# A change to a kernel

A Trainium2 kernel in Tile for eight cores. Each change is traced through the code before it is run; then its result is given, and at the end why.

## The inputs

From the reference program:

~~~python
D_MODEL = 1024
BATCH = 1
SEQ = 256
DEPTH = 2
HEAD_DIM = 64
RET_HEADS = 4
RET_DIM = RET_HEADS * HEAD_DIM
SSD_HEADS = 8
SSD_HEAD_DIM = 64
SSD_INNER = SSD_HEADS * SSD_HEAD_DIM
SSD_GROUPS = 2
SSD_STATE = 64
SSD_CONV = 4
SSD_CONV_DIM = SSD_INNER + 2 * SSD_GROUPS * SSD_STATE
SB_HEADS = 4
SB_DIM = SB_HEADS * HEAD_DIM
D_MIX = RET_DIM + SSD_INNER + SB_DIM
IN_SPLITS = (RET_DIM, RET_DIM, RET_DIM, RET_DIM, SSD_INNER, SSD_CONV_DIM, SSD_HEADS, SB_DIM, SB_DIM, SB_DIM)
D_IN = 4 * RET_DIM + SSD_INNER + SSD_CONV_DIM + SSD_HEADS + 3 * SB_DIM
CHUNK = 128
Q_BLOCK = 128
D_FF = 3584
N_EXPERTS = 8
TOP_K = 2
ROPE_BASE = 10000.0
EPS = 1e-6
N_DENSE = (DEPTH + 1) // 2
N_MOE = DEPTH // 2
kernel_name = 'hybrid_retention_ssd_stickbreaking_moe'
_drawn_inputs = setup_float32
def setup_float32(seed: int = 0) -> dict:
    key = jax.random.key(0)
    ks = jax.random.split(key, 20)
    f32 = jnp.float32
    nrm = lambda k, shape, fan: jax.random.normal(k, shape, f32) * (fan ** -0.5)
    gain = lambda k, shape: 1.0 + 0.02 * jax.random.normal(k, shape, f32)
    dt = jnp.exp(jax.random.uniform(ks[6], (DEPTH, SSD_HEADS), f32) * (math.log(0.1) - math.log(0.001)) + math.log(0.001))
    return {
        'x': jax.random.normal(ks[0], (BATCH, SEQ, D_MODEL), f32),
        'norm1_w': gain(ks[1], (DEPTH, D_MODEL)),
        'w_in': nrm(ks[2], (DEPTH, D_MODEL, D_IN), D_MODEL),
        'ret_norm_w': gain(ks[3], (DEPTH, RET_DIM)),
        'ssd_conv_w': nrm(ks[4], (DEPTH, SSD_CONV, SSD_CONV_DIM), SSD_CONV),
        'ssd_conv_b': 0.01 * jax.random.normal(ks[5], (DEPTH, SSD_CONV_DIM), f32),
        'ssd_dt_bias': dt + jnp.log(-jnp.expm1(-dt)),
        'ssd_a_log': jnp.log(jax.random.uniform(ks[7], (DEPTH, SSD_HEADS), f32, 1.0, 16.0)),
        'ssd_d': gain(ks[8], (DEPTH, SSD_HEADS)),
        'ssd_norm_w': gain(ks[9], (DEPTH, SSD_INNER)),
        'w_out': nrm(ks[10], (DEPTH, D_MIX, D_MODEL), D_MIX),
        'norm2_w': gain(ks[11], (DEPTH, D_MODEL)),
        'ffn_w_gate': nrm(ks[12], (N_DENSE, D_MODEL, D_FF), D_MODEL),
        'ffn_w_up': nrm(ks[13], (N_DENSE, D_MODEL, D_FF), D_MODEL),
        'ffn_w_down': nrm(ks[14], (N_DENSE, D_FF, D_MODEL), D_FF),
        'moe_router': nrm(ks[15], (N_MOE, D_MODEL, N_EXPERTS), D_MODEL),
        'moe_w_gate': nrm(ks[16], (N_MOE, N_EXPERTS, D_MODEL, D_FF), D_MODEL),
        'moe_w_up': nrm(ks[17], (N_MOE, N_EXPERTS, D_MODEL, D_FF), D_MODEL),
        'moe_w_down': nrm(ks[18], (N_MOE, N_EXPERTS, D_FF, D_MODEL), D_FF),
        'final_norm_w': gain(ks[19], (D_MODEL,)),
    }
def setup_float32(seed=0):
    import zlib
    import numpy as np
    out = dict(_drawn_inputs(seed))
    spreads = {}
    factors = {'ret_norm_w': 3.046, 'ssd_conv_b': 3.13, 'ssd_d': 3.156, 'final_norm_w': 2.837}
    for name, (base, spread) in spreads.items():
        noise = np.random.default_rng([zlib.crc32(name.encode()), seed]).standard_normal(out[name].shape)
        drawn = base * np.exp(spread * noise) if base else spread * noise
        out[name] = jnp.asarray(drawn.astype(out[name].dtype))
    for name, factor in factors.items():
        out[name] = (out[name] * factor).astype(out[name].dtype)
    return out
def setup_inputs():
    return {k: jnp.asarray(v).astype(jnp.bfloat16) for k, v in setup_float32(0).items()}
~~~

## The kernel

This version passes the check below. Parts that the changes do not touch are left out, as marked.

~~~python
import ml_dtypes
import numpy as np
import concourse.bass as bass
from concourse import mybir
AF = mybir.ActivationFunctionType
OP = mybir.AluOpType
AX = mybir.AxisListType
BF = mybir.dt.bfloat16
F32 = mybir.dt.float32
I32 = mybir.dt.int32
EIGHT = ("core_a", "core_b", "hbm")
EPS = 1e-6
NEG = -1e30
CAP = 128
NBUF = 14
EXPLN = "natural_log_exp_and_others"
SILU = "silu_and_others"
def input_shard_spec():
    return {
        "norm2_w": (None, EIGHT),
        "ret_norm_w": (None, ("core_a", "core_b")),
        "ssd_dt_bias": (None, EIGHT),
# ... lines 23 to 60 left out
def kernel(tc, ins, outs):
# ... lines 62 to 71 left out
    with tc.sbuf_pool(name="cst", bufs=1) as cst, tc.sbuf_pool(name="wbig", bufs=1) as wb, \
            tc.sbuf_pool(name="wk", bufs=1) as wk, tc.psum_pool(name="ps", bufs=1) as pp:
        TAGS = {"A": 4, "B": 2, "C": 1, "W": 1}
        cyc = [0]
        def ps(cols=512, dt=F32, tag=None):
            if tag is None:
                tag = "AAAABBC"[cyc[0] % 7]
                cyc[0] += 1
            return pp.tile([128, cols], dt, name="ps" + tag, tag=tag, bufs=TAGS[tag])
        def wt(shape, dt, name, tag=None, bufs=1):
            return wk.tile(shape, dt, name=name, tag=tag or name, bufs=bufs)
        def cs(shape, dt, name, tag=None):
            return cst.tile(shape, dt, name=name, tag=tag or name, bufs=1)
        def PRE(name):
            tc.keep_in_program_order(nc.scalar.preload_act_table_set(name))
# ... lines 87 to 96 left out
        WD = [[], []]
        trig = cs([128, 256], F32, "trig")
        half_ = 2312 * blk + 64 * hq
        def load_win(l):
            src = w_in[l].rearrange("(k p) e -> p k e", p=128)
            wa = wb.tile([128, 2, 8, 256], BF, name=f"wa_{l}", tag="wbuf", bufs=NBUF)
            wc = wb.tile([128, 4096], BF, name=f"wc_{l}", tag="wbuf", bufs=NBUF)
# ... lines 104 to 107 left out
            def ld(dst, src_):
                rec(e.dma_start(out=dst, in_=src_))
# ... lines 110 to 124 left out
            for a in (128, 0):
                nc.gpsimd.tensor_copy(wqk[:, :, a + 64:a + 96], wqk[:, :, a + 32:a + 64])
                nc.gpsimd.tensor_copy(wqk[:, :, a + 96:a + 128], wqk[:, :, a:a + 32])
            return w1, wqk, wv
        st_ = cs([64, 128], BF, "st_")
        nc.gpsimd.memset(st_[:], 0.0)
        cvw, cvb = ins["ssd_conv_w"], ins["ssd_conv_b"]
        sc_b = cs([128, 3, 2], BF, "sc_b")
        for k, nm in enumerate(("ssd_dt_bias", "ssd_a_log", "ssd_d")):
            nc.gpsimd.dma_start(out=sc_b[:, k, :], in_=ins[nm][:, :].rearrange("l o -> (l o)").partition_broadcast(128))
        CV = ((64, 23, 64 * pid), (0, 23, 640 + 64 * grp), (0, 13, 512 + 64 * grp))
        for (c0, r0, off) in CV:
            nc.gpsimd.dma_start(out=st_[r0 + 8:r0 + 10, c0:c0 + 64], in_=cvb[:, bass.ds(off, 64)])
        W = [load_win(0)]
        ident = cs([128, 128], F32, "ident")
        identb, iotab = idb[:, 0:128], idb[:, 128:256]
        ownb, lgam, dbias, kscale, rneg, vmean = pct[:, 0:8], pct[:, 8:9], pct[:, 9:10], pct[:, 10:11], pct[:, 11:12], pct[:, 13:14]
        nones = cs([128, 128], BF, "nones")
        nc.gpsimd.memset(nones[:], -1.0)
        onesb = cs([128, 128], BF, "onesb")
        nc.gpsimd.memset(onesb[:], 1.0)
        epsb = cs([128, 1], F32, "epsb")
        nc.vector.memset(epsb[:], EPS)
# ... lines 148 to 153 left out
        WOD = [[], []]
        def load_wout(l):
            wo = cs([128, 8, 128], BF, f"wo_{l}")
            s = ins["w_out"][l]
            WOD[l].append(nc.sync.dma_start(out=wo[64:128, :, :], in_=s[256:768, :].rearrange("(r p) d -> p r d", p=64)))
            WOD[l].append(nc.sync.dma_start(out=wo[0:64, 0:4, :], in_=s[0:256, :].rearrange("(r p) d -> p r d", p=64)))
            WOD[l].append(nc.sync.dma_start(out=wo[0:64, 4:8, :], in_=s[768:1024, :].rearrange("(r p) d -> p r d", p=64)))
            return wo
        def load_gu(tag, src, cols):
            t = wb.tile([128, 8, 512], BF, name=tag, tag="wbuf", bufs=NBUF)
            s = src.rearrange("(k p) f -> p k f", p=128)
            for hf in range(2):
                PF.append(nc.sync.dma_start(out=t[:, 4 * hf:4 * hf + 4, 0:cols], in_=s[:, 4 * hf:4 * hf + 4, 0:cols]))
            return t
        def load_dn(src, rows):
            t = wb.tile([128, 4, 1024], BF, name="wd", tag="wbuf", bufs=NBUF)
            nf = rows // 128
            for hf in range(2):
                a, b = 2 * hf, min(2 * hf + 2, nf)
                if b > a:
                    PF.append(nc.sync.dma_start(out=t[:, a:b, :], in_=src[a * 128:b * 128, :].rearrange("(f p) d -> p f d", p=128)))
            if rows % 128:
                PF.append(nc.sync.dma_start(out=t[0:rows % 128, nf, :], in_=src[nf * 128:rows, :]))
            return t
# ... lines 178 to 182 left out
        WO = [load_wout(0)]
        PF = []
        FG = load_gu("wg", ins["ffn_w_gate"][0], 448)
        nc.sync.dma_start(out=FG[:, :, 448:512], in_=ins["ffn_w_up"][0].rearrange("(k p) f -> p k f", p=128)[:, :, 384:448])
        FU = load_gu("wu", ins["ffn_w_up"][0], 384)
        FD0 = len(PF)
        FD = load_dn(ins["ffn_w_down"][0], 448)
        FD1 = len(PF)
        WO.append(load_wout(1))
        MG, MU, MD = [], [], []
# ... lines 193 to 205 left out
        SYNC = mybir.DependencyInfo(mybir.DependencyClass.Sync, mybir.DependencyReason.DATA)
        nxt = [FD1]
        def gate(dmas, ins_):
            for d in dmas:
                tc.add_manual_dep(d.ins, ins_.ins.name, SYNC, reason="load window")
        def window(n, ins_):
            gate(PF[nxt[0]:nxt[0] + n], ins_)
            nxt[0] += n
        pw = ps(tag="W")
        wmt = cs([128, 512], BF, "wmt")
        nc.vector.memset(wmt[:], 0.0)
        def warm(n):
            for _ in range(n):
                i = nc.tensor.matmul(pw[:, 0:512], lhsT=identb, rhs=wmt[:], start=True, stop=True)
                tc.keep_in_program_order(i)
        def pow_rstd(out, in_):
            nc.scalar.activation(out, in_, AF.Ln, bias=epsb[0:out.shape[0], :])
            nc.scalar.activation(out, out, AF.Exp, scale=-0.5)
        def bcast(rstd, n, tag, ptag=None):
            p = ps(tag=ptag)
            for i in range(n):
                nc.tensor.matmul(p[:, i * 128:(i + 1) * 128], lhsT=rstd[:, i:i + 1].to_broadcast([128, 128]),
                                 rhs=ident[:], start=True, stop=True)
            sb = wt([128, n * 128], F32, tag)
            nc.scalar.copy(sb[:], p[:, 0:n * 128])
            return sb
        def sigm(e, x):
            nc.scalar.activation(e, x, AF.Exp, scale=-1.0)
            nc.scalar.activation(e, e, AF.Ln, bias=1.0)
            nc.scalar.activation(e, e, AF.Exp, scale=-1.0)
        S1, S2 = [], []
        for l in range(2):
# ... lines 238 to 242 left out
        def exchange(out_t, in_t, a2a=False):
            kw = {"rearrange": "R p S f -> S p R f"} if a2a else {"repeat": "R p f -> S p R f"}
            xn_[0] += 1
            with tc.collective(replica_groups=G8, shared_outs=[out_t], sems=1, stream=f"x{xn_[0]}") as cc:
                (r,) = cc.sems
                inc = cc.remote_dma_broadcast_einops(out_t, in_t, remote_sem=r, **kw)
                cc.wait_inc(r, inc, acquire=[out_t])
        def stats(gat, c0, n):
            v = gat[:, :, c0:c0 + 4].bitcast(F32)
            ss = wt([128, 2], F32, f"ss{n}")
            nc.vector.tensor_reduce(out=ss[:], in_=v.rearrange("p r b -> p b r"), op=OP.add, axis=AX.X)
            rs = wt([128, 2], F32, f"rs{n}")
            pow_rstd(rs[:], ss[:])
            return rs
        def ssq_pay(sq, scale_col, lo, hi, dst, ptag=None):
            p = ps(tag=ptag)
            for b in range(2):
                nc.tensor.matmul(p[:, b:b + 1], lhsT=sq[lo:hi, b * 128:(b + 1) * 128], rhs=scale_col[lo:hi, :], start=True, stop=True)
            return nc.vector.tensor_copy(dst, p[:, 0:2])
        rs0 = wt([128, 2], F32, "rs0")
        ms0 = wt([128, 2], F32, "ms0")
        junk = wt([128, 1024], BF, "junk", "J2")
        n1f = cs([128, 8], F32, "n1f")
        xT0 = wt([128, 8, 260], BF, "xT0", "E2")
        with tc.manual_schedule(engines={mybir.EngineType.PE, mybir.EngineType.DVE, mybir.EngineType.Activation}):
            for _ in range(8):
                nc.tensor.matmul(pw[:, 0:512], lhsT=wmt[:, 0:128], rhs=wmt[:], start=True, stop=True)
            pn1 = ps(1024, BF)
            nc.tensor.transpose(pn1[:, 0:8], stn[:, :], identb[0:8, 0:8])
            nc.vector.tensor_copy(n1f[:], pn1[:, 0:8])
            nc.scalar.activation(junk[:], xtok[:, 0, :], AF.Square, scale=1.0 / 32, accum_out=ms0[:, 0:1])
            nc.scalar.activation(junk[:], xtok[:, 1, :], AF.Square, scale=1.0 / 32, accum_out=ms0[:, 1:2])
            for k in (0, 1, 2, 6, 3, 4, 7, 5):
                p = ps(1024, BF)
                for b in range(2):
                    nc.tensor.transpose(p[:, b * 128:(b + 1) * 128], xtok[:, b, k * 128:(k + 1) * 128], identb)
                if k < 6:
                    nc.vector.tensor_scalar(out=xT0[:, k, 0:256], in0=p[:, 0:256], scalar1=n1f[:, k:k + 1], scalar2=None, op0=OP.mult)
                else:
                    nc.scalar.mul(xT0[:, k, 0:256], p[:, 0:256], n1f[:, k:k + 1])
            for _ in range(4):
                nc.tensor.matmul(pw[:, 0:512], lhsT=identb, rhs=wmt[:], start=True, stop=True)
            pow_rstd(rs0[:], ms0[:])
            nc.scalar.copy(ident[:], identb)
        pidx = cs([128, 1], F32, "pidx")
        iota = cs([128, 128], F32, "iota")
        far = wt([128, 256], F32, "far", "t0")
        dec = cs([128, 384], F32, "dec")
        dbias2 = pct[:, 12:13]
        triu2b = cs([128, 256], BF, "triu2b")
        triub = triu2b[:, 0:128]
        lowb = cs([128, 128], BF, "lowb")
        lnegb = cs([128, 128], BF, "lnegb")
        striub = cs([128, 128], BF, "striub")
        negtri = cs([128, 128], BF, "negtri")
        sbm = cs([128, 384], BF, "sbm")
        kkm = cs([128, 128], F32, "kkm")
        ee = cs([128, 512], F32, "ee")
        def cmp(e, out, op, mul=1.0):
            e.tensor_scalar(out=out, in0=iota[:], scalar1=pidx[:, 0:1], scalar2=mul, op0=op, op1=OP.mult)
        nc.vector.tensor_copy(pidx[:], idb[:, 256:257])
        nc.vector.tensor_copy(iota[:], iotab)
        nc.vector.tensor_scalar(out=triu2b[:].rearrange("p (q t) -> p q t", q=2), in0=iota[:].rearrange("p (o t) -> p o t", o=1).to_broadcast([128, 2, 128]),
                                scalar1=pidx[:, 0:1], scalar2=None, op0=OP.is_ge)
        cmp(nc.vector, lowb[:], OP.is_lt)
        cmp(nc.vector, lnegb[:], OP.is_lt, NEG)
        kkh = cs([128, 64], BF, "kkh")
        nc.vector.tensor_tensor(out=kkh[:], in0=identb[:, 0:64], in1=identb[:, 64:128], op=OP.add)
        nc.vector.tensor_scalar(out=kkm[:].rearrange("p (q t) -> p q t", q=2), in0=kkh[:].rearrange("p (o t) -> p o t", o=1).to_broadcast([128, 2, 64]),
                                scalar1=kscale, scalar2=None, op0=OP.mult)
        cmp(nc.gpsimd, far[:, 0:128], OP.is_lt, 1e30)
        nc.gpsimd.tensor_scalar(out=far[:, 128:256], in0=iota[:], scalar1=pidx[:, 0:1], scalar2=128.0, op0=OP.subtract, op1=OP.add)
        nc.gpsimd.tensor_tensor(out=far[:, 0:128], in0=far[:, 0:128], in1=far[:, 128:256], op=OP.add)
        cmp(nc.gpsimd, sbm[:, 0:128], OP.is_le, NEG)
        nc.gpsimd.tensor_scalar(out=sbm[:, 0:128], in0=sbm[:, 0:128], scalar1=rneg, scalar2=None, op0=OP.min)
        nc.gpsimd.tensor_scalar(out=sbm[:, 128:256], in0=iota[:], scalar1=0.0, scalar2=rneg, op0=OP.mult, op1=OP.add)
        nc.gpsimd.tensor_copy(sbm[:, 256:384], sbm[:, 0:128])
        nc.gpsimd.memset(ee[64:128, 256:512], 0.0)
        cmp(nc.gpsimd, negtri[:], OP.is_le, -1.0)
        def decay():
            nc.scalar.activation(dec[:, 0:128], far[:, 0:128], AF.Exp, scale=lgam, bias=dbias2[:, 0:1])
            nc.scalar.activation(dec[:, 128:256], far[:, 128:256], AF.Exp, scale=lgam, bias=dbias)
            nc.gpsimd.tensor_copy(dec[:, 256:384], dec[:, 0:128])
            cmp(nc.gpsimd, striub[:], OP.is_gt)
        prm = cs([128, 64], F32, "prm")
        prl = cs([128, 5], F32, "prl")
        n1o, n2o, hw = prl[:, 0:1], prl[:, 1:3], prl[:, 3:5]
        sc = cs([128, 3, 2], F32, "sc")
        aneg = cs([128, 2], F32, "aneg")
        ncb1 = cs([128, 2, 2], F32, "ncb1")
        xres = wt([128, 256], F32, "xres")
        dg1 = [cs([64, 4, 64], BF, f"dg1_{l}") for l in range(2)]
        dg2 = [cs([128, 4, 128], BF, f"dg2_{l}") for l in range(2)]
        dgd = [cs([128, 64], BF, f"dgd_{l}") for l in range(2)]
        def conv_rows():
            pprm = ps(1024, BF, tag="B")
            nc.tensor.transpose(pprm[:, 0:64], st_[:, :], identb[0:64, 0:64])
            nc.vector.tensor_copy(prm[:], pprm[:, 0:64])
            for k in range(4):
                nc.vector.tensor_scalar(out=dg1[0][:, k, :], in0=identb[0:64, 0:64], scalar1=prm[0:64, 13 + k:14 + k], scalar2=None, op0=OP.mult)
        def conv_diag():
            for k in range(4):
                nc.scalar.mul(dg2[0][:, k, :], identb, prm[:, 23 + k:24 + k])
        def conv_rest():
            nc.vector.tensor_scalar(out=dgd[0][64:128, :], in0=identb[64:128, 64:128], scalar1=sc[64:128, 2, 0:1], scalar2=None, op0=OP.mult)
            nc.vector.tensor_scalar(out=ncb1[:, 0, :], in0=prm[:, 21:23], scalar1=-1.0, scalar2=None, op0=OP.mult)
            nc.vector.tensor_scalar(out=ncb1[:, 1, :], in0=prm[:, 31:33], scalar1=-1.0, scalar2=None, op0=OP.mult)
        def own_x():
            for b in range(2):
                nc.tensor.matmul(pw[:, 128 + b * 128:256 + b * 128], lhsT=xtok[:, b, bass.ds(128 * pid, 128)], rhs=identb, start=True, stop=True)
            return nc.scalar.copy, (xres[:], pw[:, 128:384])
        def late_params():
            nc.tensor.matmul(pw[:, 0:5], lhsT=stl[0:5, :], rhs=identb[0:5, 0:5], start=True, stop=True)
        def mixer(l, xT, rs, xres):
            w1, wqk, wv = W[l]
            V, A, T, G = nc.vector, nc.scalar, nc.tensor, nc.gpsimd
            mm = dict(skip_group_check=True)
            def proj(wt_, c0, m=128, tag=None):
                p = ps(tag=tag)
                for k in range(8):
                    T.matmul(p[0:m, 0:256], lhsT=wt_[:, k, c0:c0 + m], rhs=xT[:, k, 0:256], start=(k == 0), stop=(k == 7))
                return p
            s2, s1 = S2[l], S1[l]
            zr = wt([128, 256], F32, "zr")
            dtr = wt([128, 2], F32, "dtr")
            dtm = wt([128, 2], F32, "dtm")
            dt_ = wt([128, 2], F32, "dt_")
            a_ = wt([128, 2], F32, "a_")
# ... lines 371 to 375 left out
            lt = wt([128, 384], F32, "lt")
            trb = wt([128, 256], F32, "trb")
            kb = wt([128, 256], F32, "kb")
            qa = wt([128, 256], F32, "qa")
            kk = wt([128, 256], F32, "kk")
            st = wt([128, 384], F32, "st")
            e2, e1 = ee[:, 0:256], ee[0:64, 256:512]
            ez = wt([128, 256], F32, "ez")
            cx = wt([128, 256], BF, "cx")
            bs = wt([64, 256], BF, "bs")
            xdt = wt([128, 2, 64], BF, "xdt")
            mt = wt([128, 384], BF, "mt")
            gy = wt([128, 256], F32, "gy")
            sqs = wt([128, 256], BF, "sqs")
            zm = wt([128, 384], F32, "zm")
            sp = wt([128, 384], BF, "sp")
# ... lines 392 to 397 left out
            pay = pay32[:].bitcast(BF)
            b2, b1 = prm[:, 31 + l:32 + l], prm[0:64, 21 + l:22 + l]
            def scores(p, start):
                T.matmul(p[:, 0:256], lhsT=kk[:, 0:128], rhs=qa[:], start=start, stop=True, **mm)
                T.matmul(p[:, 256:384], lhsT=kk[:, 128:256], rhs=qa[:, 128:256], start=False, stop=True, **mm)
            def weigh(p, v, w, lo=0, first=True):
                T.matmul(p[lo:lo + 64, 0:256], lhsT=v[:, 0, :], rhs=w[:, 0:256], start=first, stop=False, **mm)
                T.matmul(p[lo:lo + 64, 128:256], lhsT=v[:, 1, :], rhs=w[:, 256:384], start=False, stop=True, **mm)
            with tc.manual_schedule(engines={mybir.EngineType.PE, mybir.EngineType.DVE, mybir.EngineType.Activation}):
                pv = ps(tag="C")
                for b in range(2):
                    for k in range(8):
                        T.matmul(pv[:, b * 65:(b + 1) * 65], lhsT=xT[:, k, b * 128:(b + 1) * 128], rhs=wv[:, k, 0:65], start=(k == 0), stop=(k == 7))
                if l == 0:
                    conv_rows()
                    conv_diag()
                pvv = pv[:, 0:130].rearrange("p (b c) -> p b c", b=2)
                V.tensor_tensor(out=dtr[:], in0=pvv[:, :, 64], in1=rs[:], op=OP.mult)
                if l == 0:
                    V.tensor_copy(sc[:], sc_b[:])
                    A.activation(aneg[:], sc[:, 1, :], AF.Exp)
                    V.tensor_scalar(out=aneg[:], in0=aneg[:], scalar1=-1.0, scalar2=None, op0=OP.mult)
                V.tensor_scalar(out=dtr[:], in0=dtr[:], scalar1=sc[:, 0, l:l + 1], scalar2=None, op0=OP.add)
                V.scalar_tensor_tensor(out=dtm[:], in0=dtr[:], scalar=-1.0, in1=dtr[:], op0=OP.mult, op1=OP.min)
                A.activation(dtm[:], dtm[:], AF.Exp)
                A.activation(dtm[:], dtm[:], AF.Ln, bias=1.0)
                if l:
                    rb = bcast(rs, 2, "rb", "A")
                g2 = proj(w1, 128, tag="A")
                if l == 0:
                    rb = bcast(rs, 2, "rb", "A")
                V.tensor_reduce(out=vm[:], in_=pvv[:, :, 0:64], op=OP.add, axis=AX.X)
                V.tensor_scalar(out=vm[:], in0=vm[:], scalar1=vmean, scalar2=None, op0=OP.mult)
                V.scalar_tensor_tensor(out=dt_[:], in0=dtr[:], scalar=0.0, in1=dtm[:], op0=OP.max, op1=OP.add)
                V.tensor_scalar(out=a_[:], in0=dt_[:], scalar1=aneg[:, l:l + 1], scalar2=None, op0=OP.mult)
                V.tensor_copy(ah[:, 0, :], a_[:])
                V.tensor_tensor(out=ah[:, 1, :], in0=a_[:], in1=ah[:, 0, :], op=OP.subtract)
                g1 = proj(wv, 128, 64, tag="A")
                V.tensor_tensor(out=s2[:, 3:259], in0=g2[:, 0:256], in1=rb[:], op=OP.mult)
                V.tensor_tensor(out=s1[:, 3:259], in0=g1[0:64, 0:256], in1=rb[0:64, :], op=OP.mult)
                pa = ps(tag="B")
                T.matmul(pa[:, 0:128], lhsT=identb, rhs=lnegb[:], start=True, stop=False, **mm)
                T.matmul(pa[:, 256:384], lhsT=identb, rhs=lnegb[:], start=False, stop=False, **mm)
                for q in range(2):
                    T.matmul(pa[:, 0:128], lhsT=ah[:, q, 0:1].to_broadcast([128, 128]), rhs=triub, start=False, stop=(q == 1), **mm)
                    T.matmul(pa[:, 128:384], lhsT=ah[:, q, 1:2].to_broadcast([128, 128]), rhs=triu2b[:], start=False, stop=(q == 1), **mm)
                    T.matmul(pa[:, 384:386], lhsT=triub, rhs=ah[:, q, :], start=False, stop=(q == 1), **mm)
                    T.matmul(pa[:, 386:387], lhsT=lowb[:], rhs=ah[:, q, 0:1], start=False, stop=(q == 1), **mm)
                V.tensor_scalar(out=nacs[:, 0:2], in0=pa[:, 384:386], scalar1=-1.0, scalar2=None, op0=OP.mult)
                V.tensor_copy(nacs[:, 2:3], pa[:, 386:387])
                A.activation(lt[:, 0:128], pa[:, 0:128], AF.Exp, bias=nacs[:, 0:1])
                A.activation(lt[:, 128:256], pa[:, 128:256], AF.Exp, bias=nacs[:, 2:3])
                A.activation(lt[:, 256:384], pa[:, 256:384], AF.Exp, bias=nacs[:, 1:2])
                if l == 0:
                    conv_rest()
                pc2 = ps(tag="B")
                for k in range(4):
                    T.matmul(pc2[:, 0:256], lhsT=dg2[l][:, k, :], rhs=s2[:, k:k + 256], start=(k == 0), stop=(k == 3))
                for k in range(4):
                    T.matmul(pc2[0:64, 256:512], lhsT=dg1[l][:, k, :], rhs=s1[:, k:k + 256], start=(k == 0), stop=(k == 3))
                g5 = proj(wqk, 128, tag="A")
                V.tensor_tensor(out=trb[:], in0=trig[:], in1=rb[:], op=OP.mult)
                V.tensor_tensor(out=kb[:], in0=g5[:, 0:256], in1=trig[:], op=OP.mult)
                for b in range(2):
                    V.tensor_scalar(out=vc[:, b, :], in0=pvv[:, b, 0:64], scalar1=vm[:, b:b + 1], scalar2=rs[:, b:b + 1], op0=OP.subtract, op1=OP.mult)
                G.tensor_copy(bv[:], vc[:])
                A.activation(e2, pc2[:, 0:256], AF.Exp, scale=-1.0, bias=ncb1[:, 1, l:l + 1])
                A.activation(e1, pc2[0:64, 256:512], AF.Exp, scale=-1.0, bias=ncb1[0:64, 0, l:l + 1])
                A.activation(ee[:], ee[:], AF.Ln, bias=1.0)
                A.activation(ee[:], ee[:], AF.Exp, scale=-1.0)
                g3 = proj(wqk, 0, tag="A")
                pk = ps(tag="A")
                T.matmul(pk[:, 0:256], lhsT=kkm[:], rhs=kb[:], start=True, stop=True)
                gz = proj(w1, 0, tag="A")
                if l == 0:
                    late_params()
                V.scalar_tensor_tensor(out=cx[:], in0=pc2[:, 0:256], scalar=b2, in1=e2, op0=OP.add, op1=OP.mult)
                V.tensor_tensor(out=kk[:], in0=pk[:, 0:256], in1=rb[:], op=OP.mult)
                V.tensor_tensor(out=qa[:], in0=g3[:, 0:256], in1=trb[:], op=OP.mult)
                V.tensor_tensor(out=zr[:], in0=gz[:, 0:256], in1=rb[:], op=OP.mult)
                V.scalar_tensor_tensor(out=bs[:], in0=pc2[0:64, 256:512], scalar=b1, in1=e1, op0=OP.add, op1=OP.mult)
                pz = ps(tag="C")
                scores(pz, True)
                px = ps(1024, BF, tag="B")
                for b in range(2):
                    T.transpose(px[:, b * 64:(b + 1) * 64], cx[64:128, b * 128:(b + 1) * 128], identb[64:128, 64:128])
                pcb = ps(tag="B")
                T.matmul(pcb[:, 0:256], lhsT=bs[:, 0:128], rhs=cx[0:64, :], start=True, stop=True)
                T.matmul(pcb[:, 256:384], lhsT=bs[:, 128:256], rhs=cx[0:64, 128:256], start=True, stop=True)
                if l == 0:
                    decay()
                    V.tensor_copy(prl[:], pw[:, 0:5])
                A.activation(ez[:], zr[:], AF.Exp, scale=-1.0)
                A.activation(ez[:], ez[:], AF.Ln, bias=1.0)
                V.tensor_tensor(out=zp[:], in0=pz[:, 0:384], in1=sbm[:], op=OP.add)
                A.activation(zm[:], zp[:], AF.Abs)
                A.activation(zm[:], zm[:], AF.Exp, scale=-1.0)
                A.activation(zm[:], zm[:], AF.Ln, bias=1.0)
                A.activation(ez[:], ez[:], AF.Exp, scale=-1.0)
                V.tensor_tensor(out=st[:], in0=pz[:, 0:384], in1=dec[:], op=OP.mult)
                V.tensor_tensor(out=xdt[:], in0=px[:, 0:128].rearrange("p (b c) -> p b c", b=2), in1=dt_[:].rearrange("p (b o) -> p b o", o=1).to_broadcast([128, 2, 64]), op=OP.mult)
                V.tensor_tensor(out=mt[:], in0=pcb[:, 0:384], in1=lt[:], op=OP.mult)
                V.scalar_tensor_tensor(out=sp[:], in0=zp[:], scalar=0.0, in1=zm[:], op0=OP.max, op1=OP.add)
                V.tensor_tensor(out=ez[:], in0=ez[:], in1=zr[:], op=OP.mult)
                T.matmul(pz[:, 0:384], lhsT=identb, rhs=sbm[:], start=False, stop=True, **mm)
                pr = ps(tag="A")
                weigh(pr, vc, st)
                A.activation(sqr[:], pr[0:64, 0:256], AF.Square)
                py = ps(tag="A")
                T.matmul(py[64:128, 0:256], lhsT=dgd[l][64:128, :], rhs=cx[64:128, :], start=True, stop=False, **mm)
                weigh(py, xdt, mt, 64, False)
                pvr = ps(tag="A")
                T.matmul(pvr[0:64, 0:256], lhsT=j64[:], rhs=sqr[:], start=True, stop=True)
                T.matmul(pz[:, 0:384], lhsT=negtri[:], rhs=sp[:], start=False, stop=True, **mm)
                T.matmul(pz[:, 128:256], lhsT=nones[:], rhs=sp[:, 256:384], start=False, stop=True, **mm)
                V.tensor_tensor(out=gy[64:128, :], in0=py[64:128, 0:256], in1=ez[64:128, :], op=OP.mult)
                A.activation(rr[:], pvr[0:64, 0:256], AF.Ln, bias=epsb[0:64, :])
                A.activation(ww[:], pz[:, 0:384], AF.Exp)
                A.activation(rr[:], rr[:], AF.Exp, scale=-0.5)
                A.activation(sqs[64:128, :], gy[64:128, :], AF.Square)
                G.tensor_scalar(out=pay[64:128, 0:256], in0=gy[64:128, :], scalar1=hw[64:128, l:l + 1], scalar2=None, op0=OP.mult)
                V.scalar_tensor_tensor(out=gr[:], in0=ez[0:64, :], scalar=hw[0:64, l:l + 1], in1=pr[0:64, 0:256], op0=OP.mult, op1=OP.mult)
                V.tensor_tensor(out=gr[:], in0=gr[:], in1=rr[:], op=OP.mult)
                po = ps(tag="B")
                weigh(po, bv, ww)
                if l == 0:
                    cp, args = own_x()
                    cp(*args)
                ssq_pay(sqs, s256, 64, 128, pay[:, 256:260].bitcast(F32), "B")
                rin = V.tensor_tensor(out=pay[0:64, 0:256], in0=gr[:], in1=po[0:64, 0:256], op=OP.add)
            if l == 0:
                for d in rare:
                    gate([d], rin)
                gate(WOD[1], rin)
            warm(7)
            window(3 if l == 0 else 4, rin)
            mg32 = wt([128, 8, 130], F32, f"mg{l}", "E1" if l else "E0")
            exchange(mg32[:], pay32[:])
            mg = mg32[:].bitcast(BF)
            sv = mg[:, :, 256:260].bitcast(F32)
            gs = wt([128, 4], F32, "gs")
            wo = WO[l]
            t0 = wt([128, 256], F32, "t0")
            t1 = wt([128, 256], F32, "t1")
            xn = wt([128, 256], F32, f"xmix{l}")
            with tc.manual_schedule(engines={mybir.EngineType.PE, mybir.EngineType.DVE, mybir.EngineType.Activation}):
                pp2, p0, p1, gb = ps(tag="A"), ps(tag="A"), ps(tag="A"), ps(tag="A")
                T.matmul(pp2[:, 0:256], lhsT=ident[:], rhs=xres[:], start=True, stop=False)
                for g in range(2):
                    V.tensor_reduce(out=gs[:, 2 * g:2 * g + 2], in_=sv[:, 4 * g:4 * g + 4, :].rearrange("p r b -> p b r"), op=OP.add, axis=AX.X)
                pow_rstd(gs[:], gs[:])
                for r in range(4):
# ... lines 550 to 554 left out
                for i in range(4):
                    T.matmul(gb[:, i * 128:(i + 1) * 128], lhsT=gs[:, i:i + 1].to_broadcast([128, 128]), rhs=ident[:], start=True, stop=True)
                A.copy(t0[:], p0[:, 0:256])
                A.copy(t1[:], p1[:, 0:256])
                V.tensor_tensor(out=t0[:], in0=t0[:], in1=gb[:, 0:256], op=OP.mult)
                V.tensor_tensor(out=t1[:], in0=t1[:], in1=gb[:, 256:512], op=OP.mult)
                V.tensor_tensor(out=t0[:], in0=t0[:], in1=t1[:], op=OP.add)
                V.tensor_tensor(out=xn[:], in0=pp2[:, 0:256], in1=t0[:], op=OP.add)
            return xn
        sent = []
        def send_x(x, wcol, n):
            pay32 = wt([128, 130], F32, f"payx{n}")
            pay = pay32[:].bitcast(BF)
            sq = wt([128, 256], BF, "sqx")
            nc.scalar.activation(sq[:], x[:], AF.Square)
            nc.vector.tensor_scalar(out=pay[:, 0:256], in0=x[:], scalar1=wcol, scalar2=None, op0=OP.mult)
            rin = ssq_pay(sq, s1024, 0, 128, pay[:, 256:260].bitcast(F32))
            sent.append(rin)
            if n == 1:
                gate(WD[1], rin)
                window(3, rin)
            else:
                window(10, rin)
            warm(9 if n == 1 else 6)
            g32 = wt([128, 8, 130], F32, f"gx{n}", "E0" if n == 2 else "E1")
            exchange(g32[:], pay32[:])
            return g32[:].bitcast(BF)
        x1 = mixer(0, xT0, rs0, xres)
        h1 = send_x(x1, n2o[:, 0:1], 1)
        late = [nc.gpsimd.tensor_scalar(out=dg2[1][:, k, :], in0=identb, scalar1=prm[:, 27 + k:28 + k], scalar2=None, op0=OP.mult) for k in range(4)]
        late += [nc.gpsimd.tensor_scalar(out=dg1[1][:, k, :], in0=identb[0:64, 0:64], scalar1=prm[0:64, 17 + k:18 + k], scalar2=None, op0=OP.mult) for k in range(4)]
        late.append(nc.gpsimd.tensor_scalar(out=dgd[1][64:128, :], in0=identb[64:128, 64:128], scalar1=sc[64:128, 2, 1:2], scalar2=None, op0=OP.mult))
        late.append(nc.gpsimd.tensor_scalar(out=rtr[:], in0=rt_b[:], scalar1=n2o[:, 1:2], scalar2=None, op0=OP.mult))
        for i in late:
            gate([i], sent[0])
        act = wt([128, 4, 256], BF, "act0", "J2")
        rb1 = wt([128, 256], F32, "rb")
        with tc.manual_schedule(engines={mybir.EngineType.PE, mybir.EngineType.DVE, mybir.EngineType.Activation}):
            pd = [ps(tag="A") for _ in range(4)]
            rs1 = stats(h1, 256, 1)
            nc.scalar.preload_act_table_set(SILU)
            def ffn_up(j, tag):
# ... lines 597 to 600 left out
                if j == 3:
                    pb = ps(tag="B")
                    for i in range(2):
                        nc.tensor.matmul(pb[:, i * 128:(i + 1) * 128], lhsT=rs1[:, i:i + 1].to_broadcast([128, 128]), rhs=ident[:], start=True, stop=True)
                    nc.vector.tensor_copy(rb1[:], pb[:, 0:256])
                else:
# ... lines 607 to 613 left out
            def ffn_down(j):
                m = 128 if j < 3 else 64
                for d in range(8):
                    nc.tensor.matmul(pd[d // 2][:, (d % 2) * 256:(d % 2) * 256 + 256], lhsT=FD[0:m, j, d * 128:(d + 1) * 128], rhs=act[0:m, j, :],
                                     start=(j == 3 and d % 2 == 0), stop=(j == 2), skip_group_check=True)
# ... lines 619 to 626 left out
        for q in range(4):
            dst = fpay[:, 2 * q:2 * q + 2, :]
            src = pd[q][:, :].rearrange("p (a t) -> p a t", a=2)
            if q % 2:
                rin = nc.vector.tensor_copy(dst, src)
            else:
                nc.scalar.copy(dst, src)
        window(2, rin)
        warm(8)
        frec = wt([128, 8, 256], BF, "frec", "E2")
# ... lines 637 to 642 left out
        nc.vector.tensor_tensor(out=x2[:], in0=pf[:, 0:256], in1=rb1[:], op=OP.mult)
        nc.vector.tensor_tensor(out=x2[:], in0=x2[:], in1=x1[:], op=OP.add)
        h2 = send_x(x2, n1o, 2)
        rs2 = stats(h2, 256, 2)
        x3 = mixer(1, h2, rs2, x2)
        sq = wt([128, 256], BF, "sqx")
        nc.scalar.activation(sq[:], x3[:], AF.Square)
        mpay32 = wt([128, 146], F32, "mpay")
        mpay = mpay32[:].bitcast(BF)
# ... lines 652 to 659 left out
        nc.vector.tensor_tensor(out=mpay[:, 0:256].rearrange("p (b d) -> p b d", b=2), in0=pt[:, 0:256].rearrange("p (b d) -> p b d", b=2),
                                in1=n2row[:].rearrange("p (o d) -> p o d", o=1).to_broadcast([128, 2, 128]), op=OP.mult)
        rin = nc.scalar.copy(mpay[:, 256:292].bitcast(F32), pl[:, 0:18])
        window(len(PF), rin)
        x3t = wt([128, 256], F32, "x3t")
        nc.scalar.copy(x3t[:], pt[:, 0:256])
        yT = [ps(tag="A"), ps(tag="A")]
        pg = [ps(tag="A"), ps(tag="A")]
# ... lines 668 to 673 left out
        V, A, T, G = nc.vector, nc.scalar, nc.tensor, nc.gpsimd
# ... lines 675 to 693 left out
        with tc.manual_schedule(engines={mybir.EngineType.PE, mybir.EngineType.DVE, mybir.EngineType.Activation}):
            pq = ps(tag="C")
            for _ in range(6):
                T.matmul(pw[:, 0:512], lhsT=identb, rhs=wmt[:], start=True, stop=True)
            V.tensor_reduce(out=st18[:], in_=mgx[:, :, 256:292].bitcast(F32).rearrange("p r c -> p c r"), op=OP.add, axis=AX.X)
            pow_rstd(rs3[:], st18[:, 0:2])
            for b in range(2):
                V.max(out=top[:, b, :], in_=lgr[:, b, :])
            V.tensor_tensor(out=pro[:], in0=lgr, in1=ownb.rearrange("p (o e) -> p o e", o=1).to_broadcast([128, 2, 8]), op=OP.mult)
            V.tensor_reduce(out=le[:], in_=pro[:], op=OP.add, axis=AX.X)
            V.tensor_tensor(out=msko[:], in0=le[:], in1=top[:, :, 1], op=OP.is_ge)
            A.mul(hn[:, 0, 0:6], mgx[:, 0:6, 0:128], rs3[:, 0:1])
# ... lines 706 to 710 left out
            T.matmul(pq[:, 2:3], lhsT=onesb[:], rhs=msko[:, 1:2], start=False, stop=True)
            V.tensor_tensor(out=mskb[:], in0=lgr, in1=top[:, :, 1:2].to_broadcast([128, 2, 8]), op=OP.is_ge)
            V.scalar_tensor_tensor(out=poso[:], in0=pq[:, 0:2], scalar=1.0, in1=msko[:], op0=OP.add, op1=OP.mult)
            V.tensor_scalar(out=cnt[:], in0=pq[:, 2:3], scalar1=float(CAP), scalar2=32.0, op0=OP.min, op1=OP.max)
            for b in range(2):
# ... lines 716 to 725 left out
            for q in range(2):
# ... lines 727 to 730 left out
                for z in range(2):
# ... lines 732 to 736 left out
                    else:
                        V.tensor_copy(dst, src)
            V.scalar_tensor_tensor(out=posb[:], in0=pq[:, 16:32].rearrange("p (b e) -> p b e", b=2), scalar=1.0, in1=mskb[:], op0=OP.add, op1=OP.mult)
            V.tensor_reduce(out=cmx[:], in_=pq[:, 32:40], op=OP.max, axis=AX.X)
            V.tensor_tensor(out=g2_[:], in0=top[:, :, 1], in1=top[:, :, 0], op=OP.subtract)
            V.tensor_tensor(out=le[:], in0=le[:], in1=top[:, :, 0], op=OP.subtract)
            V.tensor_tensor(out=le[:], in0=le[:], in1=rs3[:], op=OP.mult)
            V.tensor_tensor(out=g2_[:], in0=g2_[:], in1=rs3[:], op=OP.mult)
            A.activation(ge[:], le[:], AF.Exp)
            A.activation(g2_[:], g2_[:], AF.Exp)
            A.preload_act_table_set(SILU)
            V.tensor_scalar(out=g2_[:], in0=g2_[:], scalar1=1.0, scalar2=None, op0=OP.add)
            V.reciprocal(g2_[:], g2_[:])
            V.tensor_tensor(out=ge[:], in0=ge[:], in1=g2_[:], op=OP.mult)
            V.tensor_copy(geh[:, 0, :], ge[:])
            V.tensor_tensor(out=geh[:, 1, :], in0=ge[:], in1=geh[:, 0, :], op=OP.subtract)
        S = wt([128, 8, 256], BF, "S")
        def gate_up(c):
            for (pt_, wt_) in ((pg[c % 2], MG[c]), (pu[c % 2], MU[c])):
                for j in range(4):
                    for k in range(8):
                        nc.tensor.matmul(pt_[:, j * CAP:(j + 1) * CAP].shape_from_register(sr), lhsT=wt_[:, k, j * 128:(j + 1) * 128],
                                         rhs=hg[:, k, :].shape_from_register(sr), start=(k == 0), stop=(k == 7))
            ma = wt([128, 512], F32, "ma", bufs=2)
            am = wt([128, 4, CAP], BF, "am", bufs=3)
            nc.scalar.activation(ma[:], pg[c % 2][:], AF.Silu)
            nc.vector.tensor_tensor(out=am[:].rearrange("p j s -> p (j s)"), in0=pu[c % 2][:], in1=ma[:], op=OP.mult)
            return am
        def down(c, am):
            jd = [(j, d) for j in range(4) for d in range(8)] if c < 6 else [(j, d) for d in range(8) for j in range(4)]
            for j, d in jd:
                    nc.tensor.matmul(yT[d // 4][:, (d % 4) * CAP:(d % 4 + 1) * CAP].shape_from_register(sr), lhsT=MD[c][:, j, d * 128:(d + 1) * 128],
                                     rhs=am[:, j, :].shape_from_register(sr), start=(c == 0 and j == 0 and d % 4 == 0), stop=(c == 6 and j == 3), skip_group_check=True)
        def build_s(q):
            p = ps(tag="C")
            for e in range(2):
                for b in range(2):
                    nc.tensor.matmul(p[:, (2 * e + b) * 128:(2 * e + b + 1) * 128], lhsT=posb[:, b, 2 * q + e:2 * q + e + 1].to_broadcast([128, 128]),
                                     rhs=identb, start=True, stop=True)
            nc.vector.tensor_scalar(out=S[:, 2 * q:2 * q + 2, :].rearrange("p e t -> p (e t)"), in0=p[:], scalar1=pidx[:, 0:1], scalar2=None, op0=OP.is_equal)
        def second_pass():
            pos2 = wt([128, 2], F32, "pos2")
            nc.vector.tensor_scalar(out=pos2[:], in0=poso[:], scalar1=-float(CAP), scalar2=None, op0=OP.add)
            oh2 = wt([128, 2, CAP], BF, "oh")
            for b in range(2):
# ... lines 782 to 784 left out
                p = ps(tag="C")
# ... lines 786 to 788 left out
            p = ps(tag="C")
# ... lines 790 to 797 left out
            with tc.For_i(0, 3584, 512) as f0:
                wg = wb.tile([128, 8, 512], BF, name="wg", tag="wbuf", bufs=NBUF)
                wu = wb.tile([128, 8, 512], BF, name="wu", tag="wbuf", bufs=NBUF)
                wd = wb.tile([128, 4, 1024], BF, name="wd", tag="wbuf", bufs=NBUF)
# ... lines 802 to 814 left out
                y2 = [ps(tag="A"), ps(tag="A")]
# ... lines 816 to 819 left out
                for hf in range(2):
                    v = yac[:, hf * 512:(hf + 1) * 512]
                    nc.vector.tensor_tensor(out=v, in0=v, in1=y2[hf][:], op=OP.add)
            yTs2 = wt([128, 8, CAP], BF, "yTs", "J2")
            ypay2 = wt([128, 8, 128], BF, "ypay", "gb")
# ... lines 825 to 835 left out
                p = ps(tag="C")
# ... lines 837 to 843 left out
            p = ps(tag="C")
# ... lines 845 to 854 left out
                pgs = ps(tag="C")
# ... lines 856 to 895 left out
        def send_y():
            for b in range(2):
                nc.scalar.activation(junk2[:], x4[:, b * 128:(b + 1) * 128], AF.Square, scale=1.0 / 32, accum_out=ms4[:, b:b + 1])
                nc.vector.tensor_tensor(out=epay[:, b * 128:(b + 1) * 128], in0=x4[:, b * 128:(b + 1) * 128], in1=fnw[:], op=OP.mult)
            nc.vector.tensor_copy(epay[:, 256:260].bitcast(F32), ms4[:])
            exchange(eg32[:], epay32[:])
# ... lines 902 to 915 left out
~~~

## The check

Each version is built for the chip and then run in the instruction-level simulator with its race detector on. The run must end, and the outputs must be finite and agree with the reference within bounds. A version can fail by a data race, a semaphore race, a deadlock, NaN or inf, wrong values, a read of memory that it has not written, or a refusal by the build. The simulator fills memory that was never written with NaN and refuses most reads of bytes that still belong to an earlier tile. Tile gives a tile its slot at its first write; tiles of one tag take their slots in the order in which the code first writes them, while other ready work may be reordered; a deadlock over slots is found when the kernel is built. The race detector takes semaphore waits and drains, with what follows from them, as order. Queue order serves between TensorE's matmuls and transposes, except in the row-tile case below; on another engine it does not order a compute instruction's write after an earlier compute instruction's read, whatever the distance. It also counts as data races, when nothing orders them, two engines on one PSUM bank and 32-partition quadrant, reads included; two matmuls from different row tiles of one tiling mode into one bank and quadrant; and two Pool instructions in which different Q7 cores both read or both write the same 16 partitions, the cores being counted from each operand's start partition. A wait on an engine's compute instruction covers its earlier compute instructions. Most reads of SBUF or PSUM bytes last written under another tensor's name are refused, padding included.

## Change 1, to the kernel above

~~~diff
--- before.py
+++ after.py
@@ -259,6 +259,8 @@
             for b in range(2):
                 nc.tensor.matmul(p[:, b:b + 1], lhsT=sq[lo:hi, b * 128:(b + 1) * 128], rhs=scale_col[lo:hi, :], start=True, stop=True)
             return nc.vector.tensor_copy(dst, p[:, 0:2])
+        sc = cs([128, 3, 2], F32, "sc")
+        aneg = cs([128, 2], F32, "aneg")
         rs0 = wt([128, 2], F32, "rs0")
         ms0 = wt([128, 2], F32, "ms0")
         junk = wt([128, 1024], BF, "junk", "J2")
@@ -284,6 +286,8 @@
                 nc.tensor.matmul(pw[:, 0:512], lhsT=identb, rhs=wmt[:], start=True, stop=True)
             pow_rstd(rs0[:], ms0[:])
             nc.scalar.copy(ident[:], identb)
+            nc.vector.tensor_copy(sc[:], sc_b[:])
+            nc.scalar.activation(aneg[:], sc[:, 1, :], AF.Exp)
         pidx = cs([128, 1], F32, "pidx")
         iota = cs([128, 128], F32, "iota")
         far = wt([128, 256], F32, "far", "t0")
@@ -308,7 +312,7 @@
         cmp(nc.vector, lnegb[:], OP.is_lt, NEG)
         kkh = cs([128, 64], BF, "kkh")
         nc.vector.tensor_tensor(out=kkh[:], in0=identb[:, 0:64], in1=identb[:, 64:128], op=OP.add)
-        nc.vector.tensor_scalar(out=kkm[:].rearrange("p (q t) -> p q t", q=2), in0=kkh[:].rearrange("p (o t) -> p o t", o=1).to_broadcast([128, 2, 64]),
+        nc.gpsimd.tensor_scalar(out=kkm[:].rearrange("p (q t) -> p q t", q=2), in0=kkh[:].rearrange("p (o t) -> p o t", o=1).to_broadcast([128, 2, 64]),
                                 scalar1=kscale, scalar2=None, op0=OP.mult)
         cmp(nc.gpsimd, far[:, 0:128], OP.is_lt, 1e30)
         nc.gpsimd.tensor_scalar(out=far[:, 128:256], in0=iota[:], scalar1=pidx[:, 0:1], scalar2=128.0, op0=OP.subtract, op1=OP.add)
@@ -327,8 +331,6 @@
         prm = cs([128, 64], F32, "prm")
         prl = cs([128, 5], F32, "prl")
         n1o, n2o, hw = prl[:, 0:1], prl[:, 1:3], prl[:, 3:5]
-        sc = cs([128, 3, 2], F32, "sc")
-        aneg = cs([128, 2], F32, "aneg")
         ncb1 = cs([128, 2, 2], F32, "ncb1")
         xres = wt([128, 256], F32, "xres")
         dg1 = [cs([64, 4, 64], BF, f"dg1_{l}") for l in range(2)]
@@ -408,24 +410,22 @@
                 for b in range(2):
                     for k in range(8):
                         T.matmul(pv[:, b * 65:(b + 1) * 65], lhsT=xT[:, k, b * 128:(b + 1) * 128], rhs=wv[:, k, 0:65], start=(k == 0), stop=(k == 7))
-                if l == 0:
-                    conv_rows()
-                    conv_diag()
                 pvv = pv[:, 0:130].rearrange("p (b c) -> p b c", b=2)
                 V.tensor_tensor(out=dtr[:], in0=pvv[:, :, 64], in1=rs[:], op=OP.mult)
                 if l == 0:
-                    V.tensor_copy(sc[:], sc_b[:])
-                    A.activation(aneg[:], sc[:, 1, :], AF.Exp)
                     V.tensor_scalar(out=aneg[:], in0=aneg[:], scalar1=-1.0, scalar2=None, op0=OP.mult)
                 V.tensor_scalar(out=dtr[:], in0=dtr[:], scalar1=sc[:, 0, l:l + 1], scalar2=None, op0=OP.add)
                 V.scalar_tensor_tensor(out=dtm[:], in0=dtr[:], scalar=-1.0, in1=dtr[:], op0=OP.mult, op1=OP.min)
-                A.activation(dtm[:], dtm[:], AF.Exp)
-                A.activation(dtm[:], dtm[:], AF.Ln, bias=1.0)
                 if l:
                     rb = bcast(rs, 2, "rb", "A")
                 g2 = proj(w1, 128, tag="A")
                 if l == 0:
                     rb = bcast(rs, 2, "rb", "A")
+                    conv_rows()
+                A.activation(dtm[:], dtm[:], AF.Exp)
+                A.activation(dtm[:], dtm[:], AF.Ln, bias=1.0)
+                if l == 0:
+                    conv_diag()
                 V.tensor_reduce(out=vm[:], in_=pvv[:, :, 0:64], op=OP.add, axis=AX.X)
                 V.tensor_scalar(out=vm[:], in0=vm[:], scalar1=vmean, scalar2=None, op0=OP.mult)
                 V.scalar_tensor_tensor(out=dt_[:], in0=dtr[:], scalar=0.0, in1=dtm[:], op0=OP.max, op1=OP.add)
@@ -468,16 +468,15 @@
                 g3 = proj(wqk, 0, tag="A")
                 pk = ps(tag="A")
                 T.matmul(pk[:, 0:256], lhsT=kkm[:], rhs=kb[:], start=True, stop=True)
+                V.tensor_tensor(out=kk[:], in0=pk[:, 0:256], in1=rb[:], op=OP.mult)
+                V.tensor_tensor(out=qa[:], in0=g3[:, 0:256], in1=trb[:], op=OP.mult)
+                V.scalar_tensor_tensor(out=cx[:], in0=pc2[:, 0:256], scalar=b2, in1=e2, op0=OP.add, op1=OP.mult)
+                V.scalar_tensor_tensor(out=bs[:], in0=pc2[0:64, 256:512], scalar=b1, in1=e1, op0=OP.add, op1=OP.mult)
+                pz = ps(tag="C")
+                scores(pz, True)
                 gz = proj(w1, 0, tag="A")
                 if l == 0:
                     late_params()
-                V.scalar_tensor_tensor(out=cx[:], in0=pc2[:, 0:256], scalar=b2, in1=e2, op0=OP.add, op1=OP.mult)
-                V.tensor_tensor(out=kk[:], in0=pk[:, 0:256], in1=rb[:], op=OP.mult)
-                V.tensor_tensor(out=qa[:], in0=g3[:, 0:256], in1=trb[:], op=OP.mult)
-                V.tensor_tensor(out=zr[:], in0=gz[:, 0:256], in1=rb[:], op=OP.mult)
-                V.scalar_tensor_tensor(out=bs[:], in0=pc2[0:64, 256:512], scalar=b1, in1=e1, op0=OP.add, op1=OP.mult)
-                pz = ps(tag="C")
-                scores(pz, True)
                 px = ps(1024, BF, tag="B")
                 for b in range(2):
                     T.transpose(px[:, b * 64:(b + 1) * 64], cx[64:128, b * 128:(b + 1) * 128], identb[64:128, 64:128])
@@ -487,14 +486,15 @@
                 if l == 0:
                     decay()
                     V.tensor_copy(prl[:], pw[:, 0:5])
-                A.activation(ez[:], zr[:], AF.Exp, scale=-1.0)
-                A.activation(ez[:], ez[:], AF.Ln, bias=1.0)
                 V.tensor_tensor(out=zp[:], in0=pz[:, 0:384], in1=sbm[:], op=OP.add)
                 A.activation(zm[:], zp[:], AF.Abs)
                 A.activation(zm[:], zm[:], AF.Exp, scale=-1.0)
                 A.activation(zm[:], zm[:], AF.Ln, bias=1.0)
+                A.activation(ez[:], zr[:], AF.Exp, scale=-1.0)
+                A.activation(ez[:], ez[:], AF.Ln, bias=1.0)
                 A.activation(ez[:], ez[:], AF.Exp, scale=-1.0)
                 V.tensor_tensor(out=st[:], in0=pz[:, 0:384], in1=dec[:], op=OP.mult)
+                V.tensor_tensor(out=zr[:], in0=gz[:, 0:256], in1=rb[:], op=OP.mult)
                 V.tensor_tensor(out=xdt[:], in0=px[:, 0:128].rearrange("p (b c) -> p b c", b=2), in1=dt_[:].rearrange("p (b o) -> p b o", o=1).to_broadcast([128, 2, 64]), op=OP.mult)
                 V.tensor_tensor(out=mt[:], in0=pcb[:, 0:384], in1=lt[:], op=OP.mult)
                 V.scalar_tensor_tensor(out=sp[:], in0=zp[:], scalar=0.0, in1=zm[:], op0=OP.max, op1=OP.add)
@@ -511,10 +511,10 @@
                 T.matmul(pz[:, 0:384], lhsT=negtri[:], rhs=sp[:], start=False, stop=True, **mm)
                 T.matmul(pz[:, 128:256], lhsT=nones[:], rhs=sp[:, 256:384], start=False, stop=True, **mm)
                 V.tensor_tensor(out=gy[64:128, :], in0=py[64:128, 0:256], in1=ez[64:128, :], op=OP.mult)
+                V.tensor_tensor(out=sqs[64:128, :], in0=gy[64:128, :], in1=gy[64:128, :], op=OP.mult)
                 A.activation(rr[:], pvr[0:64, 0:256], AF.Ln, bias=epsb[0:64, :])
                 A.activation(ww[:], pz[:, 0:384], AF.Exp)
                 A.activation(rr[:], rr[:], AF.Exp, scale=-0.5)
-                A.activation(sqs[64:128, :], gy[64:128, :], AF.Square)
                 G.tensor_scalar(out=pay[64:128, 0:256], in0=gy[64:128, :], scalar1=hw[64:128, l:l + 1], scalar2=None, op0=OP.mult)
                 V.scalar_tensor_tensor(out=gr[:], in0=ez[0:64, :], scalar=hw[0:64, l:l + 1], in1=pr[0:64, 0:256], op0=OP.mult, op1=OP.mult)
                 V.tensor_tensor(out=gr[:], in0=gr[:], in1=rr[:], op=OP.mult)
@@ -528,7 +528,6 @@
             if l == 0:
                 for d in rare:
                     gate([d], rin)
-                gate(WOD[1], rin)
             warm(7)
             window(3 if l == 0 else 4, rin)
             mg32 = wt([128, 8, 130], F32, f"mg{l}", "E1" if l else "E0")
@@ -571,6 +570,7 @@
             rin = ssq_pay(sq, s1024, 0, 128, pay[:, 256:260].bitcast(F32))
             sent.append(rin)
             if n == 1:
+                gate(WOD[1], rin)
                 gate(WD[1], rin)
                 window(3, rin)
             else:
~~~

### Trace

1. Hunks in order:
   - `sc`, `aneg` are declared earlier (pool `cst`, own tags).
   - The `sc` copy and `aneg` Exp move to the end of the first manual block.
   - `kkm` is built on Pool instead of DVE.
   - The old `sc`, `aneg` declarations go.
   - In `mixer`, `conv_rows` (tag B) moves after the `rb` broadcast, and `conv_diag` after the `dtm` Exp/Ln.
   - `kk`, `qa`, `cx`, `bs`, `pz` (tag C) and `scores` go ahead of `gz` (tag A).
   - `zr` moves after `st`, and the `ez` Exp/Ln after `zm`.
   - `sqs` moves from ACT to DVE.
   - `gate(WOD[1], rin)` moves to `send_x(…, 1)`.

2. `sc`/`aneg`: who fills `sc_b`? `nc.gpsimd.dma_start(out=sc_b[:, k, :], …)` for k = 0, 1, 2 covers [128, 3, 2], issued before `load_win(0)`. The printed lines do not put these DMAs into a gate. `nc.vector.tensor_copy(sc[:], sc_b[:])` waits on them, and ACT reads `sc[:, 1, :]` afterwards. The negation on DVE stays in `mixer` under l == 0, so it happens once, before `a_` reads `aneg[:, l:l+1]`. Nothing upstream of those DMAs needs ACT or DVE results from later in the block, so the extra wait is only time.

3. `kkm` on Pool: output fp32 [128, 2, 64], input `kkh` bf16 with a zero step, scalar `kscale = pct[:, 10:11]`. All are SBUF, and Pool is barred only from PSUM. Another column of `pct`, `rneg`, already feeds a Pool `tensor_scalar`. Input and output start at partition 0, and `kkm` has one writer. `kkh` comes from DVE and the reader is PE (`lhsT=kkm[:]`): cross-engine dependencies, which Tile covers with semaphores. Closed.

4. `conv_rows` later, tag B with 2 slots: `pprm`, `pa`, `pc2`, `px`, `pcb`, `po`, then the `ssq_pay` tile. The order inside the tag is unchanged. `pc2` takes the slot of `pprm`, free after the copy into `prm`. Deadlock among in-order engines?
   - PE runs pv, g2, bcast, transpose, g1.
   - DVE runs dtr, dtm, prm copy, four dg1, vm, dt_.
   - ACT runs rb copy, dtm Exp, Ln, four dg2.
   - dt_ needs Ln, which needs only the earlier dtm; dg2 needs the prm copy, which needs the transpose after bcast.

   No edge goes backwards. First readers of dg1, dg2 are the pc2 matmuls, later still; `ncb1` is still built from `prm` in `conv_rest`.

5. Tag A in layer 0, 4 slots: g2→0, rb→1, g1→2, g5→3, g3→1, pk→0, gz→2, pr→3, py→0, pvr→1. Required releases: s2 frees 0, rb copy frees 1, s1 frees 2, kb frees 3; then kk frees 0 for py and qa frees 1 for pvr. `gz` keeps slot 2 until the late `zr`; nobody in the block takes slot 2 next. In layer 1 rb→0 and g2→1: g3 follows the rb copy, pk follows s2, both earlier. Closed.

6. Tag C: `pz` takes the bank of `pv`. Last reads of `pv` are the `vc` operations on DVE, before `kk` in DVE order. `scores` on PE waits for `kk`, `qa`; these need pk, g3, trb, rb, all earlier on PE. cx and bs then need e2, e1 from ACT, which need pc2 and, from earlier, `ncb1` and the `ee` memset. Does gz between `scores` and the later accumulation clear bits of `pz`? By the Trainium skill's PSUM page a first matmul clears one bank in the quadrants written; `gz` lies in another bank, so the `start=False` additions to `pz` still add. Correct.

7. `zr` and `ez`: DVE runs zp, st, zr, xdt, mt, sp, ez·zr; ACT runs Abs, Exp, Ln on zm, then Exp, Ln, Exp on ez. zr needs gz and st needs pz and dec, whose activations precede Abs. sp needs zm, ez·zr needs ez; no circle. `zr` is written before every read.

8. `sqs`: both inputs are `gy[64:128, :]`, same quadrant, so the Vector page's two-quadrant hang does not arise. Is the gy→sqs read on one engine ordered? The skill's Vector page warns that DRAIN alone does not make it safe; Tile tracks this RAW dependency and supplies the wait. `ssq_pay` reads only partitions 64:128, exactly those written. The squared values are the same.

9. Gate: the layer-1 `w_out` DMAs now wait for the `send_x` result. Consumer: `wo = WO[l]` in `mixer(1)`, after x2. Does that `rin` need them? It derives from x1, which uses `WO[0]`. `wo_1` is in `cst` with its own tag, so no `wbuf` order depends on it. Could the held sync DMAs block something needed earlier? Layer-0 `wo` and FG, FU, FD are issued ahead of them; the window DMAs are weights for the MoE. `load_win` is partly left out, but its `WD[1]` already has this same gate. The graph remains acyclic.

10. Riskiest is the new order around `pz`/`gz`; it is closed by `kk`, `qa` preceding `scores` and by `zr` preceding `ez·zr`. No fault was found, so a pass is forecast, with remaining doubt over sync queue order.

Verdict before the run: it passes the check (chance of passing: 88 in 100).

### Result

The version read memory that it had not written, or went out of bounds.

~~~text
concourse.bass_interp.WorkerFailure: Worker process crashed during simulation: 1 (exit code 1), 2 (exit code 1), 3 (exit code 1), 4 (exit code 1), 5 (exit code 1), 6 (exit code 1), 7 (exit code 1), 8 (exit code 1)
Worker 1 raised RuntimeError: Attempt to read data for sbuf tensor zr_388 (id: 90) accessed memory that's uninitialized
(The other workers' errors are in this exception's `raised`, and on stderr.)
~~~

## Trying a fix

Worker 1 reports a read of uninitialized SBUF tensor `zr_388` (id: 90); the other workers' errors are not printed. Change 1 leaves `A.activation(ez[:], zr[:], AF.Exp, scale=-1.0)` ahead of `V.tensor_tensor(out=zr[:], in0=gz[:, 0:256], in1=rb[:], op=OP.mult)` in the code. Outside a loop, Tile derives a read-after-write dependency only from a write traced earlier. In layer 0 the `ez` Exp therefore has no `zr` write to wait for, and the later write is ordered behind the read instead. The moved `zr` line set this off. Layer 1 runs the same lines with the same slip. A repair has to put the write before its first reader. Moving the three `ez` activations below the `zr` line does that and keeps `zr` after `st` and `ez` after `zm`; moving `zr` up would give up the intended DVE order.

~~~diff
--- before.py
+++ after.py
@@ -491,9 +491,9 @@
                 A.activation(zm[:], zm[:], AF.Exp, scale=-1.0)
                 A.activation(zm[:], zm[:], AF.Ln, bias=1.0)
+                V.tensor_tensor(out=st[:], in0=pz[:, 0:384], in1=dec[:], op=OP.mult)
+                V.tensor_tensor(out=zr[:], in0=gz[:, 0:256], in1=rb[:], op=OP.mult)
                 A.activation(ez[:], zr[:], AF.Exp, scale=-1.0)
                 A.activation(ez[:], ez[:], AF.Ln, bias=1.0)
                 A.activation(ez[:], ez[:], AF.Exp, scale=-1.0)
-                V.tensor_tensor(out=st[:], in0=pz[:, 0:384], in1=dec[:], op=OP.mult)
-                V.tensor_tensor(out=zr[:], in0=gz[:, 0:256], in1=rb[:], op=OP.mult)
                 V.tensor_tensor(out=xdt[:], in0=px[:, 0:128].rearrange("p (b c) -> p b c", b=2), in1=dt_[:].rearrange("p (b o) -> p b o", o=1).to_broadcast([128, 2, 64]), op=OP.mult)
                 V.tensor_tensor(out=mt[:], in0=pcb[:, 0:384], in1=lt[:], op=OP.mult)
~~~

Each `ez` Exp now follows the write of all 128 partitions and 256 columns of `zr`, so it waits for DVE. The order inside each engine stays that of change 1: `zp`, `st`, `zr` on DVE and `zm`, then `ez` on ACT. `st` needs `dec`, whose activations precede Abs, so no circle arises. No tile or PSUM slot is added. The remaining doubt is a second fault hidden by the first, most likely around the later `w_out` gate. Chance of passing: 90 in 100.

The patched version passed the check.

The run confirms that the new order of the five lines passes, in both layers; the patched version was not run on a chip. The patch cures the fault and gives up no part of the change. Moving `zr` up alone would put it ahead of `st`. Moving `st` and `zr` together to just above the Abs keeps `zp`, `st`, `zr`, and is another place to mend. The other hunks passed only together.

## Why change 1 failed

The deciding rule is how Tile finds dependencies: they come from the access history as instructions are traced, so outside a loop code order alone tells which write a read waits for, whatever the engines. Before the change, the `zr` write stood above `pz` and `scores`, well ahead of the first `ez` Exp.

A chip would be harmed: the Exp would use whatever bytes lie in that SBUF slot, and `ez` feeds `gy` and `gr`, so values would be wrong (not run).

The trace in hindsight. Step 7 went wrong. It listed each engine's order separately, looked for a circle, and closed with "`zr` is written before every read". That sentence was never tested against the printed sequence across engines, in which the first reader stands above `st` and the write below it. Step 1 even recorded both moves, and step 10 repeated the false closure as "by `zr` preceding `ez·zr`", naming a later reader and skipping the first.

Step 5 is right that "nobody in the block takes slot 2 next". The next tile of tag A after the block, `pp2`, takes it, and that comes after the `zr` write, in the patched version too. Step 6 is loose where it calls `trb` and `rb` "earlier on PE": DVE writes `trb` and ACT copies `rb`; both are traced before `kk` and `qa`, so its conclusion stands.

To carry over. When a change moves a producer or its consumer, whatever their engines, place both lines in the one traced order: outside a loop Tile makes a read depend only on writes traced before it, so a reader traced above the write does not get that write's value.
